# A change to a kernel

A Trainium2 kernel in raw Bass. Each change is traced through the code before it is run; then its result is given, and at the end why.

## The inputs

From the reference program:

~~~python
D_MODEL = 1024
BATCH = 1
SEQ = 512
DEPTH = 2
HEAD_DIM = 64
D_MIX = D_MODEL
RWKV_HEADS = (3 * D_MIX) // (8 * HEAD_DIM)
D_RWKV = RWKV_HEADS * HEAD_DIM
ATTN_HEADS = (3 * D_MIX) // (8 * HEAD_DIM)
D_ATTN = ATTN_HEADS * HEAD_DIM
D_CONV = D_MIX - D_RWKV - D_ATTN
DECAY_LORA = 32
ICLR_LORA = 32
GATE_LORA = 64
CONV_WIDTH = 31
DILATED_PATTERNS = ((128, 1), (512, 4), (2048, 16))
ATTN_BLOCK = 128
D_FF = 2816
NORM_EPS = 1e-6
RWKV_GN_EPS = 64e-5
CONV_LN_EPS = 1e-5
D_SHIFT = 3 * D_RWKV + DECAY_LORA + ICLR_LORA + GATE_LORA
D_IN = D_SHIFT + 3 * D_ATTN + 2 * D_CONV
N_A = DEPTH // 2
N_B = DEPTH - N_A
MEM_LEN = 256
MEM_HEADS = 4
MEM_DH = D_MODEL // (2 * MEM_HEADS)
MEM_WIDTH = MEM_HEADS * MEM_DH
GLA_HEADS = 4
GLA_DV = D_MODEL // (2 * GLA_HEADS)
GLA_DK = GLA_DV // 2
GLA_QK = GLA_HEADS * GLA_DK
GLA_V = GLA_HEADS * GLA_DV
GLA_RANK = 16
GLA_TAU = 16.0
GLA_CHUNK = 64
NSA_HEADS = 8
NSA_GROUPS = 2
NSA_HPG = NSA_HEADS // NSA_GROUPS
CMP_BLOCK = 32
EPS = 1e-6
def setup_inputs(seed=0):
    out = dict(first_inputs(seed))
    for name, value in second_inputs(seed + 1).items():
        if name != "x":
            out[name + "_2"] = value
    return out
def setup_inputs(seed=0):
    import zlib
    import numpy as np
    out = dict(_drawn_inputs(seed))
    spreads = {}
    factors = {'rwkv_w2': 3.643,
     'rwkv_ln_b': 5.383,
     'attn_q_norm': 4.761,
     'attn_k_norm': 4.672,
     'conv_dw_b': 2.773,
     'conv_ln_b': 5.671,
     'g_mix_2': 4.487,
     'g_ffn_2': 3.788,
     'g_mem_2': 8.0,
     'conv_b_2': 8.0,
     'a_b_alpha_2': 8.0,
     'a_g_head_2': 8.0,
     'g_kv_2': 8.0,
     'pe_k_2': 8.0,
     'pe_v_2': 34.752,
     'g_final_2': 7.939}
    for name, (base, spread) in spreads.items():
        noise = np.random.default_rng([zlib.crc32(name.encode()), seed]).standard_normal(out[name].shape)
        drawn = base * np.exp(spread * noise) if base else spread * noise
        out[name] = __import__('jax').numpy.asarray(drawn.astype(out[name].dtype))
    for name, factor in factors.items():
        out[name] = (out[name] * factor).astype(out[name].dtype)
    return out
~~~

## The kernel

This version passes the check below. Parts that the changes do not touch are left out, as marked.

~~~python
import math
from contextlib import ExitStack, contextmanager
from dataclasses import dataclass
from typing import Any
import numpy as np
import concourse.bass as bass
from concourse import mybir
F32 = mybir.dt.float32
F32R = mybir.dt.float32r
ALU = mybir.AluOpType
ACT = mybir.ActivationFunctionType
AX = mybir.AxisListType
# ... lines 13 to 25 left out
CV = 2
# ... lines 27 to 46 left out
PC1, NP1 = columns([
    ("mu", 10), ("w0", RW), ("a0", RW),
    ("k_k", RW), ("k_a", RW), ("r_k", RW), ("ln_w", RW), ("ln_b", RW), ("q_norm", 1), ("k_norm", 1),
    ("dw", TAPS * CV), ("dw_b", CV), ("cln_w", CV), ("cln_b", CV), ("lora", 3 * P)])
# ... lines 51 to 90 left out
        own = self.FIRST + self.SIZE * (self.n % 2)
# ... lines 92 to 153 left out
class Core:
# ... lines 155 to 213 left out
    def units(self, *where):
        mem, first, n = where
        flat = {"arena": self.arena, "big": self.big, "ring": self.ring, "h": self.hspace}[mem]
        return flat[:, first * T:(first + n) * T].rearrange("p (n t) -> p n t", t=T)
# ... lines 218 to 230 left out
    def sum_squares(self):
        nc = self.nc
        with self.phases.phase("squared", "added") as (block, squared, added):
            @block.scalar
            def _(act):
                for k in range(KD):
                    if k >= 2:
                        act.wait_ge(added, k - 1)
                    nc.scalar.activation(self.temps[:, k % 2, :], self.x[:, k, :], ACT.Square).then_inc(squared, 1)
# ... lines 240 to 488 left out
    def head_rstds(self, act, own, p, i):
# ... lines 490 to 501 left out
        if 0 <= n < self.HEAD_CHUNKS:
# ... lines 503 to 505 left out
            nc.scalar.activation(self.head_room(n)[0], self.pj(p.place(NORMED_FIRST + n)), ACT.Square).then_inc(own["head_squared"], 1)
# ... lines 507 to 563 left out
    def prepare_activations(self, act, own, p, i):
# ... lines 565 to 569 left out
        for cc, first in enumerate(PREPARED_AT):
            at, bt, g, bonus, sigw, a, cum, before = self.prepared_memory(cc)
            if i == first:
                act.wait_ge(own["shifted"], self.shifted_at(p, 3 + cc))
                nc.scalar.activation(bt, self.pj(3 + cc), ACT.Square, scale=self.p1("k_k", cc)).then_inc(own["k_squared"], 1)
# ... lines 575 to 591 left out
        if i == PREPARED_AT[-1] + 1:
            for c in range(CV):
                act.wait_ge(own["bank_free"], p.tiles + p.order.index(21 + c) + 1)
                nc.scalar.activation(self.pj(21 + c), self.pj(21 + c), ACT.Sigmoid).then_inc(own["conv_opened"], 1)
    def prepare_vectors(self, dve, own, p, i):
# ... lines 597 to 636 left out
        if i == p.order.index(20) + 1:
            for c in range(CV):
# ... lines 639 to 661 left out
    def make_hi(self, act, own, p, c):
        one, fresh = self.make_source(p)
        hi, _ = self.sources(p.source)
        act.wait_ge(own["made_fresh"], p.made + c + 1)
        self.nc.scalar.activation(hi[:, c, :], fresh[:, c % 2, :], ACT.Copy).then_inc(own["made_hi"], 1)
        if p.source == "mem":
            if c:
                act.wait_ge(own["made_sum"], c)
            self.nc.scalar.activation(self.mem_temps[:, 2, :], self.mem[:, c, :], ACT.Square).then_inc(own["made_squared"], 1)
# ... lines 671 to 684 left out
    def square_added(self, act, own, p, i, k):
# ... lines 686 to 690 left out
        nc.scalar.activation(self.temps[:, 3, :], chunk(self.x, i), ACT.Square).then_inc(own["x_squared"], 1)
# ... lines 692 to 721 left out
        bank, taps_done = p.banks_of(self.banks, k), own["taps_done"]
# ... lines 723 to 744 left out
    def attention_pairs(self, pairs, scale, values=(), finish=False, ahead=None):
        nc, banks = self.nc, self.banks
        units = [(c, i, b) for c, pair in enumerate(pairs) for i in reversed(range(NT)) for b in range(len(pair["sets"]))]
# ... lines 748 to 750 left out
        score_bank = lambda u, e: banks[2 * (u % 2) + e]
        ntop, den, rec = (self.small[:, i * 100:i * 100 + 100] for i in range(3))
        rows = [slice(0, HD), slice(HD, P)]
        NEG_ROW = -1e20
        assert 2 * n <= 100
        keys = [(i + 1) * P for _, i, _ in units]
        last_of = {c: max(u for u in range(n) if units[u][0] == c) for c in range(len(pairs))}
        first_of = {c: min(u for u in range(n) if units[u][0] == c) for c in range(len(pairs))}
        names = ("scored", "biased", "exped", "inverted", "normed_p", "normed_v", "turned", "copied_0", "copied_a", "copied_v", "weighed", "out_done",
                 "bias_ready", "value_turned", "value_copied", "y_logged", "y_rstd", "y_scaled",
                 "conv_mean", "conv_centred", "conv_squared", "conv_var", "conv_logged", "conv_rstd", "conv_normed")
        with self.phases.phase(*names) as (block, *sems):
            own = dict(zip(names, sems))
            (scored, biased, exped, inverted, normed_p, normed_v, turned, copied_0, copied_a, copied_v, weighed,
             out_done, bias_ready, value_turned, value_copied) = sems[0:15]
            copied = lambda u, e: copied_0 if e == 0 else copied_v if u % 2 else copied_a
            copies = lambda u, e: u + 1 if e == 0 else u // 2 + 1
            @block.sync
            def _(sp):
                if ahead is not None:
                    self.load_ahead(sp, *ahead)
            @block.tensor
            def _(pe):
                for g, (src, _) in enumerate(values):
                    for j in range(NT):
                        mm = nc.tensor.transpose(banks[4 + g][:, j * P:(j + 1) * P], src[:, j * P:(j + 1) * P], self.c("ident", P))
                    mm.then_inc(value_turned, 1)
                for s in range(n + 3):
                    if s < n:
                        c, i, b = units[s]
                        if s >= 2:
                            pe.wait_ge(biased, 2 * (s - 1))
                        if finish and s == 1:
                            pe.wait_ge(own["y_logged"], 2)
                        q, k = pairs[c]["q"][:, i * P:(i + 1) * P], pairs[c]["sets"][b]["k"]
                        for a in range(0, keys[s], 2 * P):
                            w = min(2 * P, keys[s] - a)
                            for e in range(2):
                                mm = nc.tensor.matmul(score_bank(s, e)[:, a:a + w], q[rows[e], :], k[rows[e], a:a + w],
                                                      start=True, stop=True)
                                if a + w == keys[s]:
                                    mm.then_inc(scored, 1)
                    if finish:
                        self.finish_sums(pe, own, s)
                    if s >= 3:
                        u = s - 3
                        c, i, b = units[u]
                        for e in range(2):
                            pe.wait_ge(copied(u, e), copies(u, e))
                        out = banks[6 + c % 2]
                        before = pairs[c].get("before")
                        if u == first_of[c]:
                            if c >= 2:
                                pe.wait_ge(out_done, c - 1)
                            if finish and c == 1:
                                pe.wait_ge(own["conv_logged"], 1)
                            if before is not None:
                                nc.tensor.matmul(out[:, :], before[0], before[1], start=True, stop=False, skip_group_check=True)
                        for j in range(i + 1):
                            for e in range(2):
                                mm = nc.tensor.matmul(out[rows[e], i * P:(i + 1) * P], pairs[c]["sets"][b]["v"](j, e), ET[:, u % 2, e, j * P:(j + 1) * P],
                                                      start=(before is None and u == first_of[c] and j == 0),
                                                      stop=(u == last_of[c] and j == i), skip_group_check=True)
                        mm.then_inc(weighed, 1)
                    if 2 <= s <= n + 1:
                        u = s - 2
                        if u == 0 and values:
                            pe.wait_ge(value_copied, len(values))
                        for e in range(2):
                            pe.wait_ge(normed_v if e else normed_p, u + 1)
                            if u >= 1:
                                pe.wait_ge(copied(u - 1, e), copies(u - 1, e))
                            for a in range(0, keys[u], P):
                                mm = nc.tensor.transpose(banks[4 + e][:, a:a + P], SE[:, u % 4, e, a:a + P], self.c("ident", P))
                            mm.then_inc(turned, 1)
            @block.scalar
            def _(act):
                if finish:
                    self.finish_logs(act, own)
                for g in range(0, len(values), 2):
# ... lines 831 to 836 stand in the diff
                            one = SE[:, s % 4, e, 0:keys[s]]
                            at = 2 * s + e
                            nc.scalar.activation(one, one, ACT.Exp, scale=-1.0, bias=ntop[:, at:at + 1],
                                                 accum_out=den[:, at:at + 1]).then_inc(exped, 1)
                    if s >= 2:
                        u = s - 2
                        act.wait_ge(turned, 2 * u + 1)
                        if u >= 2:
                            act.wait_ge(weighed, u - 1)
                        nc.scalar.activation(ET[:, u % 2, 0, 0:keys[u]], banks[4][:, 0:keys[u]], ACT.Copy).then_inc(copied_0, 1)
                        if u % 2 == 0:
                            act.wait_ge(turned, 2 * u + 2)
                            nc.scalar.activation(ET[:, u % 2, 1, 0:keys[u]], banks[5][:, 0:keys[u]], ACT.Copy).then_inc(copied_a, 1)
                    if finish:
                        self.finish_activations(act, own, s, n)
            @block.gpsimd
            def _(pool):
                for u in range(n):
                    c, i, b = units[u]
                    pool.wait_ge(inverted, (2 if pairs[c].get("gates") is not None else 1) * (u + 1))
                    one = SE[:, u % 4, 0, 0:keys[u]]
                    nc.gpsimd.tensor_scalar(one, one, rec[:, 2 * u:2 * u + 1], None, ALU.mult).then_inc(normed_p, 1)
            @block.vector
            def _(dve):
                v = nc.vector
                made_bias = 0
                def make_bias(c):
                    nonlocal made_bias
                    for to, dist, slope, rest in pairs[c]["make_bias"]:
                        v.scalar_tensor_tensor(to, dist, slope, rest, ALU.mult, ALU.add).then_inc(bias_ready, 1)
                        made_bias += 1
                def invert(u):
                    c, i, b = units[u]
                    r = rec[:, 2 * u:2 * u + 2]
                    dve.wait_ge(exped, 2 * u + 2)
                    gates = pairs[c].get("gates")
                    v.reciprocal(r, den[:, 2 * u:2 * u + 2]).then_inc(inverted, 1)
                    if gates is not None:
                        dve.wait_ge(inverted, 2 * u + 1)
                        v.tensor_tensor(r, r, gates(i, b), ALU.mult).then_inc(inverted, 1)
                    dve.wait_ge(inverted, (1 if gates is None else 2) * (u + 1))
                    one = SE[:, u % 4, 1, 0:keys[u]]
                    v.tensor_scalar(one, one, rec[:, 2 * u + 1:2 * u + 2], None, ALU.mult).then_inc(normed_v, 1)
                make_bias(0)
                for g in range(1, len(values), 2):
                    dve.wait_ge(value_turned, g + 1)
                    v.tensor_copy(values[g][1], banks[4 + g][:, :].rearrange("p (n f) -> p n f", f=P)).then_inc(value_copied, 1)
                for s in range(n + 3):
                    if s < n:
                        c, i, b = units[s]
                        if s == first_of[c]:
                            dve.wait_ge(bias_ready, made_bias)
                        for e in range(2):
                            dve.wait_ge(scored, 2 * s + e + 1)
                            if s >= 4:
                                dve.wait_ge(turned, 2 * (s - 4) + 2)
                            at = 2 * s + e
                            v.tensor_tensor_reduce(
                                out=SE[:, s % 4, e, 0:keys[s]], in0=score_bank(s, e)[:, 0:keys[s]],
                                in1=pairs[c]["bias"][e][:, T - keys[s]:T],
                                scale=-scale, scalar=-NEG_ROW, op0=ALU.add, op1=ALU.min,
                                accum_out=ntop[:, at:at + 1]).then_inc(biased, 1)
                        if s == first_of[c] and c + 1 < len(pairs):
                            make_bias(c + 1)
                    if 1 <= s <= n:
                        invert(s - 1)
                    if 2 <= s <= n + 1:
                        u = s - 2
                        if u % 2:
                            dve.wait_ge(turned, 2 * u + 2)
                            if u >= 2:
                                dve.wait_ge(weighed, u - 1)
                            v.tensor_copy(ET[:, u % 2, 1, 0:keys[u]], banks[5][:, 0:keys[u]]).then_inc(copied_v, 1)
                    if s >= 3 and s - 3 == last_of[units[s - 3][0]]:
                        c = units[s - 3][0]
                        dve.wait_ge(weighed, s - 2)
                        v.tensor_copy(pairs[c]["out"], banks[6 + c % 2][:, :]).then_inc(out_done, 1)
                    if finish:
                        self.finish_vectors(dve, own, s)
    def p1(self, name, at=0, n=1):
# ... lines 917 to 924 left out
    def rwkv_chunks(self):
# ... lines 926 to 937 left out
        y, sq, _ = self.output_memory()
# ... lines 939 to 953 left out
        taps = [(j, c) for j in reversed(range(TAPS)) for c in range(CV)]
        names = ("multiplied", "kept_v", "kept_a", "stepped_0", "stepped_1", "added_0", "added_1", "ends_scaled", "term_ready", "added",
                 "y_ready", "squared", "var_sum")
        with self.phases.phase(*names) as (block, multiplied, kept_v, kept_a, stepped_0, stepped_1, added_0, added_1, ends_scaled, term_ready, added,
# ... lines 958 to 963 left out
            def _(pe):
# ... lines 965 to 987 left out
                def finish():
# ... lines 989 to 1095 left out
                finish()
# ... lines 1097 to 1102 left out
            def _(act):
# ... lines 1104 to 1129 left out
                for cc in range(RW):
                    act.wait_ge(y_ready, cc + 1)
                    nc.scalar.activation(sq[:, cc, :], y[:, cc, :], ACT.Square).then_inc(squared, 1)
            @block.vector
            def _(dve):
                v = nc.vector
                def masked(name, to, which):
                    for cc in range(RW):
                        dve.wait_ge(multiplied, made(name, cc))
                        v.tensor_tensor(chunks(to[cc]), chunks(bank_of[name, cc][:, :]), mask(which), ALU.mult).then_inc(kept_v, 1)
                def increased(name, to, old, ready):
                    for cc in range(RW):
                        dve.wait_ge(multiplied, made(name, cc))
                        if ready is not None:
                            dve.wait_ge(kept_v, in_v(ready, cc))
                        v.tensor_tensor(to[cc], old[cc], bank_of[name, cc][:, :], ALU.add).then_inc(kept_v, 1)
                masked("lt", LT, "m16T")
                masked("l", L, "m16")
                for cc in range(RW):
                    dve.wait_ge(kept_v, in_v("lt", cc))
                    v.tensor_tensor(chunks(IT[cc]), chunks(LT[cc]), mask("ident2"), ALU.add).then_inc(kept_v, 1)
                masked("l", O32, "m32")
                masked("l", O64, "m64")
                masked("ka", KA, "strictT")
                increased("up1", IT, IT, "started")
                for cc in range(RW):
                    v.tensor_tensor(chunks(MT[cc]), mask("ident2"), end(cc), ALU.mult).then_inc(ends_scaled, 1)
                increased("up2", IT, IT, "up1")
                masked("g", G, "inclT")
                increased("up3", IT, IT, "up2")
                masked("rk", RK, "inclT")
                for cc in range(RW):
                    v.tensor_tensor(chunks(Fb[cc]), chunks(Fb[cc]), end(cc), ALU.mult).then_inc(ends_scaled, 1)
                    v.tensor_tensor(chunks(Fk[cc]), chunks(Fk[cc]), end(cc), ALU.mult).then_inc(ends_scaled, 1)
                for cc in range(RW):
                    dve.wait_ge(kept_a, in_a("turn", cc))
                    dve.wait_ge(multiplied, made("up4", cc))
                    v.tensor_tensor(LT[cc], L2T[cc], bank_of["up4", cc][:, :], ALU.add).then_inc(kept_v, 1)
                increased("up4t", IT, IT, "up3")
                increased("up5", IT, IT, "up4t")
                increased("q", Fr, Fr, None)
                dve.wait_ge(ends_scaled, RW)
                increased("mt", MT, MT, None)
                for c in range(1, NCH - 1):
                    for e in range(2):
                        dve.wait_ge(stepped[e], c)
                        if c == 1:
                            dve.wait_ge(kept_a, in_a("n2", RW - 1))
                        to = N[rows[e], :, c * CH:(c + 1) * CH]
                        v.tensor_tensor(to, to, scan_banks[e][rows[e], 0:RW * CH].rearrange("p (c f) -> p c f", c=RW), ALU.add).then_inc(added_to[e], 1)
                for cc in range(RW):
                    dve.wait_ge(multiplied, made("y3", cc))
                    v.tensor_copy(y[:, cc, :], bank_of["y3", cc][:, :]).then_inc(y_ready, 1)
    def dilated_attention(self, ahead):
        vt = self.units("arena", 15, 3).rearrange("p u t -> p (u t)").rearrange("p (n f) -> p n f", f=AT * P)
        bias = self.units("arena", 6, 6)
        pairs = []
        for c in range(AT):
            values = lambda j, e, c=c: vt[:, j, c * P + e * HD:c * P + (e + 1) * HD]
            heads = [2 * c, 2 * c + 1]
            pairs.append(dict(q=self.pj(10 + c), sets=[dict(k=self.pj(13 + c), v=values)], bias=[bias[:, h, :] for h in heads],
                              make_bias=[(bias[:, h, :], self.c("dist", T), -8.0 * dilated_slopes()[h], self.c("log_count", T)) for h in heads],
                              out=self.mix[:, RW + c, :]))
        self.attention_pairs(pairs, HD ** -0.5, values=[(self.pj(16 + c), vt[:, :, c * P:(c + 1) * P]) for c in range(AT)], finish=True, ahead=ahead)
    def conv_memory(self):
        slots = [self.c("causal", T), self.c("zero", T), self.pj(21), self.mix[:, 5, :]]
        return self.proj[:, 19:19 + CV, 1:T + 1], self.mix[:, RW + AT:RW + AT + CV, :], slots
    def output_memory(self):
        return self.units("arena", 12, 3), self.units("arena", 18, 3), self.units("arena", 30, 3)
    def output_banks(self):
        return self.banks[2], self.banks[3], self.banks[7]
    def load_ahead(self, sp, name, first, kc, n):
        landed = self.slot_sems[self.chains % 2]
        for j in range(n):
            sp.dma_start(self.tile_raw[:, j, 0:kc * P], self.weight_part(name, first, j)).then_inc(landed[j], 16)
    def finish_sums(self, pe, own, s):
        nc, bank = self.nc, self.banks[7]
        _, acc, _ = self.conv_memory()
        if s == 1:
            pe.wait_ge(own["y_logged"], 3)
            for c in range(CV):
# ... lines 1211 to 1216 stand in the diff
            mm.then_inc(own["conv_var"], 1)
    def finish_logs(self, act, own):
# ... lines 1219 to 1224 stand in the diff
        _, _, rs = self.output_memory()
        conv_log, conv_rs = self.units("h", 2, 1)[:, 0, :], self.units("h", 3, 1)[:, 0, :]
        if s == 1:
# ... lines 1228 to 1243 stand in the diff
    def finish_vectors(self, dve, own, s):
        v, y_scaled = self.nc.vector, own["y_scaled"]
        _, acc, _ = self.conv_memory()
        y, _, rs = self.output_memory()
        conv_rs = self.units("h", 3, 1)[:, 0, :]
        if s == 1:
            dve.wait_ge(own["conv_mean"], 1)
            for c in range(CV):
                v.scalar_tensor_tensor(acc[:, c, :], self.banks[7][:, :], -1.0 / (CV * P), acc[:, c, :], ALU.mult, ALU.add).then_inc(own["conv_centred"], 1)
        if s in (5, 6, 7):
            cc = s - 5
            _, _, g, bonus = self.prepared_memory(cc)[0:4]
            dve.wait_ge(own["y_rstd"], cc + 1)
            v.scalar_tensor_tensor(y[:, cc, :], y[:, cc, :], self.p1("ln_w", cc), rs[:, cc, :], ALU.mult, ALU.mult).then_inc(y_scaled, 1)
            dve.wait_ge(y_scaled, 2 * cc + 1)
            v.scalar_tensor_tensor(y[:, cc, :], y[:, cc, :], self.p1("ln_b", cc), bonus, ALU.add, ALU.add).then_inc(y_scaled, 1)
            dve.wait_ge(y_scaled, 2 * cc + 2)
            v.tensor_tensor(self.mix[:, cc, :], y[:, cc, :], g, ALU.mult)
        if s == 8:
            dve.wait_ge(own["conv_rstd"], 1)
            for c in range(CV):
                dve.wait_ge(own["conv_centred"], c + 1)
                v.scalar_tensor_tensor(acc[:, c, :], acc[:, c, :], self.p1("cln_w", c), conv_rs, ALU.mult, ALU.mult).then_inc(own["conv_normed"], 1)
    def conv_terms(self, act, taps, first, n, term_ready, added):
        z, acc, slots = self.conv_memory()
        for k in range(first, min(first + n, len(taps))):
            j, c = taps[k]
            late = TAPS - 1 - j
            if k >= 4:
                act.wait_ge(added, k - 3)
            w = self.p1("dw", j * CV + c)
            if late == 0:
                self.nc.scalar.activation(acc[:, c, :], z[:, c, :], ACT.Identity, bias=self.p1("dw_b", c), scale=w).then_inc(term_ready, 1)
            else:
                self.nc.scalar.activation(slots[k % 4][:, 0:T - late], z[:, c, 0:T - late], ACT.Copy, scale=w).then_inc(term_ready, 1)
    def conv_sums(self, pool, taps, term_ready, added):
        _, acc, slots = self.conv_memory()
        for k, (j, c) in enumerate(taps):
            late = TAPS - 1 - j
            pool.wait_ge(term_ready, k + 1)
            if late == 0:
                pool.sem_inc(added, 1)
            else:
                if k >= CV:
                    pool.wait_ge(added, k - CV + 1)
                self.nc.gpsimd.tensor_tensor(acc[:, c, late:], acc[:, c, late:], slots[k % 4][:, 0:T - late], ALU.add).then_inc(added, 1)
    def first_mixers(self, layer):
        self.rwkv_chunks()
        self.dilated_attention(ahead=("w_out", layer * KD, KD, 2))
    def layer_products(self, layer):
        gains = lambda n: self.p2(n, layer * KD, KD)
        gate = gated(("gu1", layer * 2 * KF, KD), "x")
        down = residual(("down1", layer * 2 * KD, KF // 2), 2, "hid", 0.5, gains("norm_mix"))
        w_in = projected(("w_in", layer * M_IN, KD), M_IN, "x", self.proj[:, :, 1:T + 1], beside=[self.masks_load()],
                         order=W_IN_ORDER, heads=True)
        return gate, down, w_in
    def layer_end(self, layer, next_gain):
        w_out = residual(("w_out", layer * KD, KD), 1, "mix", 1.0, self.p2("norm_ffn2", layer * KD, KD))
        gate = gated(("gu2", layer * 2 * KF, KD), "x")
        down = residual(("down2", layer * 2 * KD, KF // 2), 2, "hid", 0.5, next_gain)
        return w_out, gate, down
    def p2(self, name, at=0, n=1):
        a = PC2[name] + at
        return self.par2[:, a:a + n]
    def memory_products(self, layer):
        at = 19 * (T + 1)
        kv = self.big[:, at:at + 8 * MEM_T].rearrange("p (n t) -> p n t", t=MEM_T)
        self.mk, self.memory_values = kv[:, 0:4, :], kv[:, 4:8, :]
        self.mv = self.units("ring", 9, 2)
        return projected(("w_mem", layer * KD, KD), KD, "mem", kv, n=MEM_T, gain=self.p2("g_mem", layer * KD, KD))
    def memory_attention(self, first, done, gla=False, nsa=False, ahead=None):
        nc, banks, scale = self.nc, self.banks, P ** -0.5
        n = 4 * NT
        SE, ET = (self.units(mem, at, 2).rearrange("p u t -> p (u t)").rearrange("p (s t) -> p s t", t=MEM_T)
                  for mem, at in ((("arena", 24), ("arena", 26)) if nsa else (("ring", 0), ("ring", 2))))
        ntop, den, rec = (self.small[:, 100 + i * 100:200 + i * 100] for i in range(3))
        NEG_ROW = -1e20
        names = ("scored", "biased", "exped", "inverted", "weighted", "turned", "copied_a", "copied_v", "weighed", "out_done",
                 "values_turned", "values_copied", *(self.GLA_SIGNALS if gla else self.NSA_SIGNALS if nsa else ()))
        with self.phases.phase(*names) as (block, *sems):
# ... lines 1324 to 1447 left out
        z, low, mag, cum, ein, eout, _ = self.decay_memory(0)
# ... lines 1449 to 1493 left out
        S = self.units("arena", 20, 8).rearrange("p u t -> p (u t)").rearrange("p (c n f) -> p c n f", c=2, f=P)
# ... lines 1495 to 1502 left out
        Kh, Vt, S, A = self.gla_units()
        _, sq, _ = self.gla_room()
# ... lines 1505 to 1558 left out
    def gla_activations(self, act, own, s, n):
        nc, banks = self.nc, self.banks
        Kh, Vt, _, _ = self.gla_units()
# ... lines 1562 to 1570 left out
        if s in (14, 15):
            for h in (2 * s - 28, 2 * s - 27):
                act.wait_ge(own["stored"], h + 1)
                nc.scalar.activation(sq[:, h, :], o[:, h, :], ACT.Square).then_inc(own["squared"], 1)
# ... lines 1575 to 1583 left out
        Kh, Vt, S, A = self.gla_units()
        o, _, _ = self.gla_room()
# ... lines 1586 to 1616 left out
        o, _, rs = self.gla_room()
# ... lines 1618 to 1657 left out
        both = [self.units("arena", at, 2).rearrange("p u t -> p (u t)").rearrange("p (c i e w) -> p c i e w", c=4, i=NT, e=2) for at in (28, 30)]
# ... lines 1659 to 1736 left out
        bias, S, top, den, rec = self.weights_memory()
# ... lines 1738 to 1855 left out
        core = Core(nc, ctx, dram)
# ... lines 1857 to 1859 left out
        core.chain([gate, down, w_in], source="x", gain=p2("norm_ffn1", 0))
# ... lines 1861 to 1940 left out
~~~

## The check

Each version is built for the chip and then run in the instruction-level simulator with its race detector on. The run must end, and the outputs must be finite and agree with the reference within bounds. A version can fail by a data race, a semaphore race, a deadlock, NaN or inf, wrong values, a read of memory that it has not written, or a refusal by the build. The simulator fills memory that was never written with NaN and refuses most reads of bytes that still belong to an earlier tile.

## Change 1, to the kernel above

~~~diff
--- before.py
+++ after.py
@@ -831,6 +831,8 @@
                     act.wait_ge(value_turned, g + 1)
                     nc.scalar.activation(values[g][1], banks[4 + g][:, :].rearrange("p (n f) -> p n f", f=P), ACT.Copy).then_inc(value_copied, 1)
                 for s in range(n + 2):
+                    if finish and s == 2:
+                        self.finish_squares(act, own)
                     if s < n:
                         for e in range(2):
                             act.wait_ge(biased, 2 * s + e + 1)
@@ -1211,6 +1213,7 @@
                 mm = nc.tensor.matmul(bank[:, :], self.c("ones", P), acc[:, c, :], start=(c == 0), stop=(c == CV - 1))
             mm.then_inc(own["conv_mean"], 1)
         if s == 3:
+            pe.wait_ge(own["conv_centred"], CV)
             for c in range(CV):
                 pe.wait_ge(own["conv_squared"], c + 1)
                 mm = nc.tensor.matmul(bank[:, :], self.c("ones", P), self.units("h", c, 1)[:, 0, :], start=(c == 0), stop=(c == CV - 1))
@@ -1219,6 +1222,11 @@
         _, _, rs = self.output_memory()
         for cc in range(RW):
             self.nc.scalar.activation(rs[:, cc, :], self.output_banks()[cc][:, :], ACT.Ln, bias=self.c("eps_gn"), scale=1.0 / HD).then_inc(own["y_logged"], 1)
+    def finish_squares(self, act, own):
+        _, acc, _ = self.conv_memory()
+        for c in range(CV):
+            act.wait_ge(own["conv_centred"], c + 1)
+            self.nc.scalar.activation(self.units("h", c, 1)[:, 0, :], acc[:, c, :], ACT.Square).then_inc(own["conv_squared"], 1)
     def finish_activations(self, act, own, s, n):
         nc = self.nc
         _, acc, _ = self.conv_memory()
@@ -1228,16 +1236,12 @@
             for cc in range(RW):
                 act.wait_ge(own["y_logged"], cc + 1)
                 nc.scalar.activation(rs[:, cc, :], rs[:, cc, :], ACT.Exp, scale=-0.5).then_inc(own["y_rstd"], 1)
-        if s == 2:
-            for c in range(CV):
-                act.wait_ge(own["conv_centred"], c + 1)
-                nc.scalar.activation(self.units("h", c, 1)[:, 0, :], acc[:, c, :], ACT.Square).then_inc(own["conv_squared"], 1)
         if s == 4:
             act.wait_ge(own["conv_var"], 1)
             nc.scalar.activation(conv_log, self.banks[7][:, :], ACT.Ln, bias=self.c("eps5"), scale=1.0 / (CV * P)).then_inc(own["conv_logged"], 1)
             act.wait_ge(own["conv_logged"], 1)
             nc.scalar.activation(conv_rs, conv_log, ACT.Exp, scale=-0.5).then_inc(own["conv_rstd"], 1)
-        if s == n + 1:
+        if s == 9:
             for c in range(CV):
                 act.wait_ge(own["conv_normed"], c + 1)
                 nc.scalar.activation(acc[:, c, :], acc[:, c, :], ACT.Silu, bias=self.p1("cln_b", c))
~~~

### Trace

1. The diff, hunk by hunk.
   - `attention_pairs`, scalar block: `self.finish_squares(act, own)` is called at the top of trip `s == 2` when `finish` is set. It affects `conv_centred`, `conv_squared`, `acc` and h units 0 and 1.
   - `finish_sums`, `s == 3`: adds `pe.wait_ge(own["conv_centred"], CV)` ahead of the matmuls into bank 7.
   - New method `finish_squares`: two Squares from `acc[:, c, :]` into `self.units("h", c, 1)`, each waiting `conv_centred >= c + 1` and incrementing `conv_squared`.
   - `finish_activations`: the same two Squares leave the end of trip 2.
   - `finish_activations`: the Silu over `acc` moves from `s == n + 1` to `s == 9`.

2. Sizes. `finish=True` is passed only by `dilated_attention`. Its q chunks start at 10, k at 13 and v at 16, so AT is 3. With T = 512 and P = 128, NT is 4, and each pair has one set. `units` has 3·4·1 = 12 entries. The line defining `n` is left out, but `assert 2 * n <= 100` and `keys`, indexed by unit, agree with n = 12. The scalar loop `range(n + 2)` runs s = 0..13, so trip 9 exists and Silu is issued once per chunk. The vector and tensor loops run 0..14.

3. Can the scalar queue at the top of trip 2 wait for something that needs its own later work? It needs `conv_centred` 1, then 2, produced by the vector queue in `finish_vectors(s=1)`.
   - The vector queue first needs `scored` 3 and 4 (tensor trip 1), and `invert(0)` needs `exped >= 2` (scalar trip 0).
   - It then needs `conv_mean >= 1`, from `finish_sums` at tensor trip 1, which waits `y_logged >= 3`. Those increments come from `finish_logs`, before the scalar loop.
   - The tensor queue in trip 1 also waits `y_logged >= 2` before scoring into banks 2 and 3, again met before the loop.
   - The value copies before the scalar loop wait `value_turned`, which the tensor queue raises before its own loop.
   
   None of these needs scalar trip 2, so the chain closes. In the old place the scalar queue had already waited `biased >= 6`, which the vector queue raises after trip 1, so the centring was needed by then in any case.

4. Are the Squares' inputs ready? The centring is `v.scalar_tensor_tensor(acc[:, c, :], self.banks[7][:, :], ...).then_inc(own["conv_centred"], 1)` for c = 0, 1. All increments come from one engine, whose queue is strict FIFO. Value 1 covers chunk 0 and value 2 covers chunk 1. `act.wait_ge(own["conv_centred"], c + 1)` matches each read.

5. What did the old place cover that the new one does not? Formerly the Squares followed the waits `biased >= 5` and `>= 6` of trip 2. Those increments are issued on the vector queue after both centrings, so `conv_squared >= 1` used to imply that both reads of bank 7 were over. Now `conv_squared >= 1` can be met once centring c = 0 is done, with centring c = 1 still reading bank 7.
   The tensor queue at s = 3 writes bank 7 with `start=(c == 0)`. Its other waits do not cover this: `biased >= 4` comes from vector trip 1 before the centring, and `normed_v >= 1` from `invert(0)` also precedes it. Without more, bank 7 would have a read against a write.
   The added `pe.wait_ge(own["conv_centred"], CV)` demands 2. CV is 2 and exactly two increments exist, so both reads have completed before the first matmul. The Trainium skill's PSUM page requires this separation by bank, since a collision is an error on the chip rather than a stall. The suspicion closes on that added line.

6. Does the new tensor wait form a cycle? It sits in tensor trip 3. The centring needs only `conv_mean`, incremented in tensor trip 1, plus step 3's conditions. The wait for `conv_squared` 1 and 2 then depends on the scalar top of trip 2, which step 3 shows is reachable. No cycle.

7. Who else touches h units 0 and 1, and bank 7? The only printed reader of the h units here is the variance matmul, which waits `conv_squared >= c + 1`. `conv_log` and `conv_rs` use units 2 and 3. The places of SE and ET are in left-out lines and unchanged; the Squares move ahead of only one trip's exp and copy work.
   Bank 7 is next read by the Ln of scalar trip 4 after `conv_var >= 1`. Attention output for pair c = 1 uses bank 6 + 1 = 7, first at u = 4, tensor s = 7, after `conv_logged >= 1`. Both waits remain.

8. Does moving the Squares disturb other scalar work? In trip 2 the two Exps wait `biased` 5 and 6, then unit 0's copy waits `turned >= 1`. Transposing unit 0 needs `normed_p >= 1` and `normed_v >= 1`, from `exped` 2, already raised in trip 0. The vector queue in trip 2 runs `invert(1)` on `exped >= 4`, raised by scalar trip 1. Nothing awaited by the Squares depends on trip 2's Exps.

9. Silu at s = 9: is `acc` finished? `finish_vectors(s=8)` waits `conv_rstd >= 1` (scalar trip 4) and writes `acc[:, c, :]`, incrementing `conv_normed`. The Silu waits `conv_normed >= c + 1`, so each chunk is normalised before it is read and overwritten in place.
   Deadlock? Scalar trip 9 has already waited `biased` 19 and 20, from vector trip 9, which follow the `conv_normed` increments of vector trip 8. The vector queue in trip 8 needs `scored` 17 and 18, `turned >= 10` and `exped >= 16` (scalar trip 7). It also needs the copy and out work of earlier units. None comes from the scalar finish part of trip 9.

10. Does anything touch `acc` between trips 9 and 13? `acc` is `mix[:, RW + AT + c]`, units 6 and 7. The vector queue writes `mix[:, cc, :]` for units 0..2 in trips 5 to 7, and `pairs[c]["out"]` for units 3..5. The mean matmul read `acc` before the centring through `conv_mean`. The Squares read it before the normalisation through `conv_squared`, `conv_var` and `conv_rstd`. No access in the window overlaps the Silu, and its operands are those of the old call.

11. Does anything depend on the Silu being last on the scalar queue? It carried no increment before and carries none now, so no wait counts it. Scalar trips 10 to 13 only add Exps and copies on other memory. Switching the activation table between Silu and Exp costs time; the Trainium skill's ScalarE page says a load is placed before each activation that needs one.

12. Semaphore totals: `conv_squared` gets 2 increments as before, `conv_centred` keeps 2 and gains a waiting engine, and `conv_normed` keeps 2. The waits are thresholds on semaphores each raised by one engine, so no foreign increment can meet them. Other callers have `finish` false and skip all of it.

13. Weighing: the riskiest new access is the variance matmul into bank 7 in tensor trip 3 against the second centring read, and `pe.wait_ge(own["conv_centred"], CV)` closes it. The early Silu is closed by `conv_normed`. No cycle, stray write or changed value was found, so the forecast is that the version passes.

Verdict before the run: it passes the check (chance of passing: 95 in 100).

### Result

The version passed the check. It also gave the right result on a Trainium2 chip.

## Why change 1 passed

A near version failed with a data race:

~~~text
PsumBankConflict: PSUM bank conflict (core 0): PE WRITE(bank7) and the earlier DVE READ(bank7) both use PSUM bank 7, partitions 0-31, and nothing orders them: the earlier instruction is DVE instruction #392 and engine PE is only synchronized with DVE instructions through #391.
[cut]
~~~

From that version to this one:

~~~diff
--- before.py
+++ after.py
@@ -1214,4 +1214,5 @@
             mm.then_inc(own["conv_mean"], 1)
         if s == 3:
+            pe.wait_ge(own["conv_centred"], CV)
             for c in range(CV):
                 pe.wait_ge(own["conv_squared"], c + 1)
~~~

The easiest place to break was PSUM bank 7 between the second centring and the variance matmul. `finish_vectors` at `s == 1` issues two `scalar_tensor_tensor` reads of `self.banks[7]`, one per c, each incrementing `conv_centred`. `finish_squares` now runs before trip 2's waits on `biased`, so the first Square, and with it `conv_squared >= 1`, depends only on `conv_centred >= 1`. The tensor queue at `s == 3` could then start its first matmul into bank 7 while the second centring still reads it.

The near version lacks only `pe.wait_ge(own["conv_centred"], CV)`. Its message names `PE WRITE(bank7)` against `DVE READ(bank7)`, with PE synchronized through #391 and the read at #392; these are likely the first and second centring. The added wait demands 2 of exactly two increments, so both reads are over.

In the kernel before the change, the Squares followed `act.wait_ge(biased, 2 * s + e + 1)` of trip 2, values 5 and 6, which the vector queue raises after both centrings.

The rule, that two engines touching one bank and quadrant must be ordered, comes from the message and the Trainium skill's PSUM page. The early Silu is kept right by `act.wait_ge(own["conv_normed"], c + 1)`.

The trace in hindsight. The forecast was right. Step 5 decided it: it found that `conv_squared >= 1` no longer covers the second centring, and closed this on the added wait. The near version's message confirms that reasoning.
Step 9 holds on a recount: scalar trip 9 waits `biased` 19 and 20, which vector trip 9 raises after the `conv_normed` increments of vector trip 8. 
Steps 2 and 7 rested on left-out lines: the definition of `n`, and the places of SE and ET. The pass settles both doubts for the simulator; the chip run gave the right result.

To carry over. When an activation that signals a matmul is moved ahead of other waits on its queue, check whether those waits also covered a later read of the PSUM bank the matmul overwrites, and whether a direct wait replaces them.
